# A change to a kernel

A Trainium2 kernel in raw Bass for eight cores. Each change is traced through the code before it is run; then its result is given, and at the end why.

## The inputs

From the reference program:

~~~python
D_MODEL = 2048
BATCH = 1
SEQ = 256
DEPTH = 1
NSA_HEADS = 16
NSA_KV_HEADS = 4
NSA_Q_PER_KV = NSA_HEADS // NSA_KV_HEADS
NSA_HEAD_DIM = 128
CMP_BLOCK = 32
CMP_STRIDE = 16
SLC_BLOCK = 64
SLC_TOP = 16
WINDOW = 512
Q_BLOCK = 128
ROPE_THETA = 500000.0
ROPE_DIM = NSA_HEAD_DIM // 4
SSM_D_INNER = D_MODEL
SSM_HEAD_DIM = 64
SSM_HEADS = SSM_D_INNER // SSM_HEAD_DIM
SSM_GROUPS = 4
SSM_HEADS_PER_GROUP = SSM_HEADS // SSM_GROUPS
SSM_STATE = 128
SSM_CONV = 4
SSM_CHUNK = 128
SSM_CONV_CH = SSM_D_INNER + 2 * SSM_GROUPS * SSM_STATE
PEER_HEADS = 8
PEER_N_KEYS = 128
PEER_N_EXPERTS = PEER_N_KEYS * PEER_N_KEYS
PEER_D_KEY = 256
PEER_TOPK = 16
TOKEN_BLOCK = 128
Q_COLS = NSA_HEADS * NSA_HEAD_DIM
KV_COLS = 3 * 2 * NSA_KV_HEADS * NSA_HEAD_DIM
NSA_GATE_COLS = 3 * NSA_HEADS
Z_COLS = SSM_D_INNER
XBC_COLS = SSM_CONV_CH
DT_COLS = SSM_HEADS
MERGE_COLS = 2 * D_MODEL
IN_SIZES = (Q_COLS, KV_COLS, NSA_GATE_COLS, Z_COLS, XBC_COLS, DT_COLS, MERGE_COLS)
EPS = 1e-6
~~~

The reference program's inputs, by name, type and shape, before any split over the cores:

~~~text
x: float32 [1, 256, 2048]
attn_norm: float32 [1, 2048]
w_in: float32 [1, 2048, 14416]
gate_bias: float32 [1, 2, 2048]
nsa_cmp_pos: float32 [1, 2, 32, 128]
nsa_cmp_w1: float32 [1, 2, 4096, 128]
nsa_cmp_b1: float32 [1, 2, 128]
nsa_cmp_w2: float32 [1, 2, 128, 128]
ssm_conv_w: float32 [1, 4, 3072]
ssm_conv_b: float32 [1, 3072]
ssm_dt_bias: float32 [1, 32]
ssm_a_log: float32 [1, 32]
ssm_d: float32 [1, 32]
ssm_norm: float32 [1, 2048]
w_branch_nsa: float32 [1, 2048, 2048]
w_branch_ssm: float32 [1, 2048, 2048]
w_out: float32 [1, 2048, 2048]
ffn_norm: float32 [1, 2048]
peer_w_q: float32 [1, 2048, 2048]
peer_sub_keys: float32 [1, 8, 2, 128, 128]
peer_u: float32 [1, 16384, 2048]
peer_v: float32 [1, 16384, 2048]
final_norm: float32 [2048]
~~~

## The kernel

This version passes the check below. Parts that the changes do not touch are left out, as marked.

~~~python
from contextlib import ExitStack
import numpy as np
import concourse.bass as bass
from concourse import mybir
from concourse.alu_op_type import AluOpType as ALU
ACT = mybir.ActivationFunctionType
AX = mybir.AxisListType
F32 = mybir.dt.float32
F32R = mybir.dt.float32r
U32 = mybir.dt.uint32
I32 = mybir.dt.int32
I16 = mybir.dt.int16
BF16 = mybir.dt.bfloat16
P = 128
CORES = 8
D = 2048
KT = D // P
S = 256
ST = S // P
OWN = S // CORES
OWN_AT = S - OWN
J = P // OWN
COLS = D // J
EPS = 1e-6
NEG = -1e30
FLOOR = -3.0e38
HEADS, GROUPS, HD = 16, 4, 128
R = HEADS // GROUPS
SCALE = HD ** -0.5
CB, CS = 32, 16
NC = S // CS - CB // CS + 1
GN = GROUPS * NC
ROPE = HD // 4
THETA = 500000.0
SH, SHG, SPD = 32, 8, 64
CONV = 4
X_T, B_T = 16, 4
PH, NKEY, TOPK = 8, 128, 16
PASSES = PH // J
EXPERTS = PASSES * TOPK
PIECE = 2048
# ... lines 42 to 47 stand in the diff
AHEAD = 7
BLOCKS = 5
EQUALS = 4
PICKS = 16
PARTS = 3
AFTER_X = 10
C_IDENT, C_ONES, C_TRI, C_SAME, C_IOTA = 0, P, 2 * P, 3 * P, 4 * P
C_END = C_IOTA + 16
T_MASK, T_CB, T_C01, T_TRI, T_QCOS, T_QSIN = 0, S, S + NC, S + 2 * NC, S + 2 * NC + ST * OWN, \
    S + 2 * NC + ST * OWN + ROPE // 2
T_END = T_QSIN + ROPE // 2
V_AN, V_CW, V_CBI, V_B1, V_POS, V_DTB, V_AL, V_D, V_W2 = 0, 16, 112, 136, 138, 202, 234, 266, 298
V_END = V_W2 + 2 * P
GIVEN = (V_END + T_END + 15) // 16 * 16
O_SN, O_FFN, O_FIN = range(3)
def stream_order():
    of = lambda kind, n=KT: [(kind, i) for i in range(n)]
    def spread_over(heavy, light):
# ... lines 66 to 87 left out
K_AT = {"cmpk": 0, "slck": 4, "wink": 8, "cmpv": 12}
def core_tables(core):
# ... lines 90 to 99 left out
    for st in range(ST):
        at = r[:, None] + st * P
        table[:, T_TRI + st * OWN:T_TRI + (st + 1) * OWN] = (at >= pad) & (at <= OWN_AT + np.arange(OWN)[None, :])
# ... lines 103 to 105 left out
    key_table = np.concatenate([np.tile(np.cos(ang), (2, 1)), np.concatenate([-np.sin(ang), np.sin(ang)])], axis=1)
# ... lines 107 to 110 left out
class Steps:
    def __init__(self, eng, sem):
        self.eng, self.sem, self.n = eng, sem, 0
    def mark(self, ins):
        self.n += 1
        ins.then_inc(self.sem, 1)
    def wait(self):
        self.eng.wait_ge(self.sem, self.n)
    def __call__(self, ins):
        self.mark(ins)
# ... lines 121 to 124 left out
def build(nc, a):
    with ExitStack() as ctx:
        def sb(name, n, dt=F32, stack=ctx):
            return stack.enter_context(nc.sbuf_tensor(name + "_sb", [P, n], dt))
        def sem(name):
            return ctx.enter_context(nc.semaphore(name))
        with ExitStack() as as_rounded:
            ring_lo = sb("ring_lo", SLOTS * PIECE, F32R, as_rounded)
            h_hi = sb("h_hi", KT * S, F32R, as_rounded)
            w_hi = sb("w_hi", 2 * PIECE, F32R, as_rounded)
            h_lo = sb("h_lo", KT * S, F32R, as_rounded)
        ring = sb("ring", SLOTS * PIECE)
        late = sb("late", KT * S)
        equal = [sb(f"equal{n}", 2 * PIECE, BF16) for n in range(EQUALS)]
        h_end = sb("h_end", KT * 64)
        tok = sb("tok", ST * D)
        kT = sb("kT", KT * S)
        mT = sb("mT", ST * SH * OWN)
        vtok = sb("vtok", ST * 2 * 512)
        bT = kT[:, 0:B_T * S]
        conv_buf = sb("conv_buf", 2 * S)
        xs_buf = sb("xs_buf", 2 * S)
        c_T = sb("c_T", GROUPS * OWN)
        q_row, z_row, g0_row, g1_row, sq_row = (sb(n, COLS) for n in ("q_row", "z_row", "g0_row", "g1_row", "sq_row"))
        c_pre = q_row[:, 0:S]
        qT = sb("qT", 512)
        oT = qT
        late_rows = late[:, 0:4 * COLS]
        x2_row, h2_row, fT = (late[:, n * COLS:(n + 1) * COLS] for n in (4, 5, 6))
        kc, vc = sb("kc", GN), sb("vc", GROUPS * HD)
        dtT = conv_buf[:, 0:S]
        hid_row, hid = xs_buf[:, 0:P], xs_buf[:, P:P + 2 * GN]
        const, given = sb("const", C_END), sb("given", GIVEN)
        par, table = given[:, 0:V_END], given[:, V_END:V_END + T_END]
        dt_s = sb("dt_s", 64 * 9)
        key_table, blocks = sb("key_table", 2 * S), sb("blocks", P)
        stat = sb("stat", 160)
        own_x = sb("own_x", COLS)
        pick = g0_row
        id_f, id_low, weight = sb("id_f", EXPERTS), sb("id_low", EXPERTS), sb("weight", EXPERTS)
        rest, count = sb("rest", 2 * EXPERTS), sb("count", EXPERTS)
        v_rows = sb("v_rows", EXPERTS, I32)
        parts = sb("parts", PARTS * EXPERTS, BF16)
# ... lines 168 to 174 stand in the diff
        iota16 = const[:, C_IOTA:C_IOTA + 16]
        own_eye = ident[:, P - OWN:P]
        own_tri = table[:, T_TRI:T_TRI + ST * OWN]
        def own_par(k):
            return late_rows[:, k * COLS:(k + 1) * COLS]
        def slot_ap(n, width=PIECE):
            at = (n % SLOTS) * PIECE
            return ring[:, at:at + width]
        bias_rows = {"mg0": g0_row[0:J, :], "mg1": g1_row[0:J, :]}
        norm_rows = late[0:J, 4 * COLS:7 * COLS]
        own_sums = tok[:, 0:SH * OWN]
        placed = [tok[:, 2048:2048 + CB * GN], vtok[:, 0:CB * GN]]
        probs = [tok[:, b * 512:(b + 1) * 512] for b in range(2)]
        probs_T = [tok[:, 1024 + b * 512:1024 + (b + 1) * 512] for b in range(2)]
        cmp_probs, cmp_probs_T = tok[:, 2048:2048 + GN], tok[:, 2112:2112 + GROUPS * P]
        def sq_pair(c):
            return kT[:, c * 1024:c * 1024 + 512]
        def rot_tmp(n):
            return tok[0:ROPE, (n % 2) * 512:(n % 2 + 1) * 512]
        h_rep = kT[:, 0:D]
        top = kT[:, D:2 * D]
        sub_keys = vtok
        ids_diag = [tok[:, s * 2048:(s + 1) * 2048] for s in range(PASSES)]
        ids_all = mT[:, 0:EXPERTS * P // 2].bitcast(I16)
        unread = top.bitcast(BF16)
        landed = [sem(f"landed{k}") for k in range(SLOTS)]
        gathered = [sem(f"gathered{k}") for k in range(ROUND)]
# ... lines 202 to 204 left out
        v_step, a_step = sem("v_step"), sem("a_step")
        x_in = [sem(f"x_in{c}") for c in range(4)]
        E = {}
        def ev(name):
            if name not in E:
                E[name] = sem(name)
            return E[name]
# ... lines 212 to 214 left out
        def lo_ap(n):
            at = (n % SLOTS) * PIECE
            return ring_lo[:, at:at + PIECE]
        def hi_of(m):
            return w_hi[:, (m % 2) * PIECE:(m % 2 + 1) * PIECE]
# ... lines 220 to 226 left out
        for e in range(EXPERTS):
            gathers.append(("v", e))
            if e + LEAD < EXPERTS:
                gathers.append(("u", e + LEAD))
        def pick_ap(e):
            return pick[:, (e % PICKS) * OWN:(e % PICKS + 1) * OWN]
# ... lines 233 to 235 left out
            return bank[2 + e // BLOCKS][:, (e % BLOCKS) * PARTS * OWN:(e % BLOCKS + 1) * PARTS * OWN]
        def gather_no(kind, e):
            return gathers.index((kind, e))
        def home(m):
            k = m % ROUND
            return slot_ap(N_STREAM + k) if k < SLOTS else (tok[:, 0:PIECE], vtok[:, :])[k - SLOTS]
        def wait_gathered(eng, m):
            eng.wait_ge(gathered[m % ROUND], 16 * (m // ROUND + 1))
        def bank_end(e):
            return (e // BLOCKS + 1) * BLOCKS
        @block.sync
        def _(sp):
            for c in range(4):
                sp.dma_start(tok[:, c * 1024:(c + 1) * 1024], a["x_T"][c]).then_inc(x_in[c], 16)
            for n, (kind, i) in enumerate(STREAM):
                if n >= SLOTS:
                    sp.wait_ge(piece_used, n - SLOTS + 1)
# ... lines 253 to 260 stand in the diff
                pe.wait_ge(landed[n % SLOTS], 16 * (n // SLOTS + 1))
            def wait_bank_read(o):
                if 2 <= o < FIRST_OUT["b"] + 2:
                    pe.wait_ge(tile_kept, o - 1)
                elif o >= 2:
                    pe.wait_ge(ev("conv"), o - 1 - FIRST_OUT["b"])
            def feature_tile(n, kind, i):
                o, m = out_of(kind, i), HEAVY.index((kind, i))
                hi, lo = hi_of(m), lo_ap(n)
                wait_bank_read(o)
                pe.wait_ge(hi_ready, m + 1)
                for part, (w, x) in enumerate(((hi, h_hi), (hi, h_lo), (lo, h_hi))):
                    if m == 0 and part == 1:
                        pe.wait_ge(ev("h_lo"), 4)
                    if part == 2:
                        pe.wait_ge(lo_ready, m + 1)
                    for k in range(KT):
                        if m == 0 and part == 0 and k % 4 == 0:
# ... lines 279 to 304 left out
            def own_piece(n, kind, i, lhs, per=1):
# ... lines 306 to 309 left out
                for k in range(per):
                    kt = i * per + k
                    for j in range(J):
                        at = k * J * cols + j * cols
                        mm = pe.matmul(b[j * OWN:(j + 1) * OWN, 0:cols], lhs(kt), w[:, at:at + cols],
# ... lines 315 to 361 left out
            def w1_piece(n, m):
# ... lines 363 to 366 left out
                for l in range(8):
                    at = m * 8 + l
                    for c in range(2):
                        mm = pe.matmul(bank[7][c * 64:c * 64 + GN, 0:P], placed[c][:, at * GN:(at + 1) * GN],
                                       w[:, (l * 2 + c) * P:(l * 2 + c + 1) * P], start=(at == 0), stop=(at == CB - 1))
# ... lines 372 to 393 left out
            def scores(g):
# ... lines 395 to 397 left out
                for b in range(2):
                    at = (K_AT[("slck", "wink")[b]] + g) * S
                    mm = pe.matmul(bank[4 + g % 2][:, b * S:(b + 1) * S], q_group(g), kT[:, at:at + S],
# ... lines 401 to 414 left out
            def attend(g):
# ... lines 416 to 418 left out
                for b in range(2):
                    for st in range(ST):
                        at = (b * ST + st) * 512 + g * P
                        pe.matmul(o, vtok[:, at:at + P], pt[:, (b * ST + st) * P:(b * ST + st + 1) * P],
# ... lines 423 to 471 left out
            def ssm_out():
# ... lines 473 to 475 left out
                for h in range(SHG):
                    for st in range(ST):
                        for g in range(GROUPS):
                            head = g * SHG + h
                            mm = pe.matmul(bank[7][g * OWN:(g + 1) * OWN, h * SPD:(h + 1) * SPD],
                                           mT[:, st * SH * OWN + head * OWN:st * SH * OWN + (head + 1) * OWN],
                                           tok[:, st * D + head * SPD:st * D + (head + 1) * SPD],
# ... lines 483 to 486 left out
            def turn_own_x(c):
                pe.wait_ge(x_in[c], 16)
                for q in range(KT // J):
                    at = (c * (KT // J) + q) * S
                    mm = pe.matmul(bank[4][c * OWN:(c + 1) * OWN, q * P:(q + 1) * P], tok[:, at + OWN_AT:at + S], ident,
# ... lines 492 to 571 left out
            turn_rows(h2_row, bank[4], ev("yn_turned"))
# ... lines 573 to 582 left out
            join_rows(stat[:, 0:1], bank[6], ev("x2_sum"))
            pe.wait_ge(ev("h2_ready"), 1)
            turn_rows(h2_row, bank[4], ev("h2_turned"))
# ... lines 586 to 595 left out
            for s, kind in enumerate(("wqa", "wqb")):
                for i in range(8):
# ... lines 598 to 600 left out
                    if (kind, i) == ("wqa", 3):
                        for j in range(J):
                            rows = slice(j * OWN, (j + 1) * OWN)
                            pe.matmul(bank[(0, 1, 6, 7)[j]][:, :], same[rows, :], h2_row[rows, :], start=True, stop=True)\
# ... lines 605 to 612 left out
                for c in range(2):
                    for j in range(J):
                        at = ((s * J + j) * 2 + c) * NKEY
                        mm = pe.matmul(bank[5][j * OWN:(j + 1) * OWN, c * NKEY:(c + 1) * NKEY],
                                       qT[:, c * P + j * OWN:c * P + (j + 1) * OWN], sub_keys[:, at:at + NKEY],
                                       start=True, stop=True)
                mm.then_inc(ev("key_scores"), 1)
            pe.wait_ge(ev("h_rep_kept"), J)
            for j in range(J):
                for h in range(2):
                    pe.matmul(bank[h][j * OWN:(j + 1) * OWN, 0:S], ident[:, j * OWN:(j + 1) * OWN],
                              x2_row[:, h * S:(h + 1) * S], start=True, stop=False)
            def push(e):
                pe.wait_ge(ev("equal_made"), e + 1)
                pe.wait_ge(ev("shares_made"), e + 1)
                for later in range(e, SHARED):
                    mm = pe.matmul(sum_ap(later), equal[e % EQUALS][:, (later - e) * P:(later - e + 1) * P], share_ap(e),
                                   start=(e == 0 and later % BLOCKS == 0), stop=True, skip_group_check=True)
                mm.then_inc(ev("pushed"), 1)
            def add_rows(e):
                m = gather_no("v", e)
                wait_gathered(pe, m)
# ... lines 635 to 640 stand in the diff
                mm.then_inc(ev("v_used"), 1)
            spread_ids(1)
            pushes = 0
            for e in range(EXPERTS - 1):
                while pushes < min(e + BLOCKS + min(e // 4, 4), SHARED):
                    push(pushes)
                    pushes += 1
# ... lines 648 to 659 stand in the diff
                pe.wait_ge(ev("x3_sq"), h + 1)
                mm = pe.matmul(bank[6][:, 0:1], same, stat[:, 80 + h:81 + h], start=(h == 0), stop=(h == 1))
                if h == 1:
                    mm.then_inc(ev("x3_sum"), 1)
            pe.wait_ge(ev("picked"), EXPERTS)
            for q in range(QUARTERS):
                last_quarter(q)
            join_half(0)
            join_half(1)
        @block.gpsimd
        def _(pool):
            pool.memset(ones, 1.0).then_inc(ev("shapes_made"), 1)
            pool.wait_ge(ev("shapes_made"), 1)
            pool.affine_select(ident, ones, pattern=[[-1, P]], compare_op=ALU.is_equal, fill=0.0, base=0,
                               channel_multiplier=1).then_inc(ev("shapes_made"), 1)
            pool.affine_select(tri, ones, pattern=[[1, P]], compare_op=ALU.is_ge, fill=0.0, base=0,
                               channel_multiplier=-1).then_inc(ev("shapes_made"), 1)
# ... lines 677 to 685 left out
                                 tok[:, c * 1024:(c + 1) * 1024].rearrange("p (k t) -> p k t", k=4)[:, :, S - 64:S])\
                    .then_inc(ev("h_end"), 1)
            wait_used(pool, "x", X_T - 1)
            pool.dma_start(norm_rows, a["row_par"][:, 2 * COLS:]).then_inc(ev("norms_in"), 16)
            pool.wait_ge(ev("m_ready"), ST)
            pool.dma_start(sub_keys[:, :], a["sub_keys"]).then_inc(ev("sub_keys_in"), 16)
            def wait_home_free(m):
                if m < SLOTS:
                    pool.wait_ge(piece_used, N_STREAM + m - SLOTS + 1)
                elif m == SLOTS:
                    pool.wait_ge(ev("ids_spread"), 4)
                elif m == SLOTS + 1:
                    pool.wait_ge(ev("key_scores"), PASSES)
                else:
                    last_kind, last = gathers[m - ROUND]
                    pool.wait_ge(ev("u_used" if last_kind == "u" else "v_used"), last + 1)
            for m, (kind, e) in enumerate(gathers):
# ... lines 703 to 717 stand in the diff
                                            bass.IndirectOffsetOnAxis(ap=v_rows[:, e:e + 1], axis=0),
                                            bounds_check=NKEY * NKEY - 1, oob_is_err=False)\
                        .then_inc(gathered[m % ROUND], 16)
                else:
                    pool.indirect_dma_start(home(m), None, a["peer_" + kind],
                                            bass.IndirectOffsetOnAxis(ap=expert[:, e:e + 1], axis=0))\
                        .then_inc(gathered[m % ROUND], 16)
        @block.scalar
        def _(act):
            st = Steps(act, a_step)
            act.dma_start(given[:, :], a["given"]).then_inc(ev("given_in"), 16)
            def copy(out, x):
                return act.activation(out, x, ACT.Copy)
            def root(src, count):
                act.wait_ge(ev(src), count)
                act.activation(stat[:, 2:3], stat[:, 1:2], ACT.Sqrt).then_inc(ev(src + "_root"), 1)
            for c in range(4):
# ... lines 735 to 739 left out
            act.activation(mT[:, S:2 * S], mT[:, 0:S], ACT.Sqrt).then_inc(ev("x_root"), 1)
# ... lines 741 to 756 left out
            def keep_tile(kind, i):
# ... lines 758 to 760 left out
                at = (K_AT[kind] + i) * S
                copy(kT[:, at:at + S], bank[out_of(kind, i) % 2][:, 0:S]).then_inc(tile_kept, 1)
# ... lines 763 to 781 left out
            def exp_scores(g):
                act.wait_ge(ev("scored"), g + 1)
                for b in range(2):
                    part = probs[g % 2][:, b * S:(b + 1) * S]
                    act.activation(part, part, ACT.Exp, bias=stat[:, 16 + g * 2 + b:17 + g * 2 + b],
                                   accum_out=stat[:, 32 + g * 2 + b:33 + g * 2 + b]).then_inc(ev("exps"), 1)
# ... lines 788 to 799 left out
            for n, (kind, i) in enumerate(STREAM[:AT["bs", 0]]):
# ... lines 801 to 823 left out
                if (kind, i) == ("slck", 1):
                    act.wait_ge(ev("dt_in"), 1)
                    act.activation(dt_s[:, 192:256], dt_s[:, 128:192], ACT.Exp, scale=-1.0).then_inc(ev("dt_exp"), 1)
# ... lines 827 to 837 left out
                elif (kind, i) == ("wink", 2):
                    act.wait_ge(ev("hid_turned"), 1)
                    for c in range(2):
                        act.activation(hid[:, c * GN:(c + 1) * GN], bank[6][:, c * 64:c * 64 + GN], ACT.Gelu,
                                       bias=par[:, V_B1 + c:V_B1 + c + 1]).then_inc(ev("hid_ready"), 1)
# ... lines 843 to 849 left out
                elif (kind, i) == ("v", 7):
                    act.wait_ge(ev("cmp_scored"), 1)
                    for g in range(GROUPS):
                        part = cmp_probs[:, g * NC:(g + 1) * NC]
                        act.activation(part, part, ACT.Exp, bias=stat[:, 48 + g:49 + g],
                                       accum_out=stat[:, 56 + g:57 + g]).then_inc(ev("cmp_exps"), 1)
# ... lines 856 to 885 left out
            root("y_var", 1)
# ... lines 887 to 891 left out
            root("x2_var", 1)
# ... lines 893 to 903 left out
            for s, kind in enumerate(("wqa", "wqb")):
# ... lines 905 to 910 left out
                if s == 0:
                    act.wait_ge(ev("choice_in"), 1)
                    act.activation(choice_gate[:, 0:TOPK], choice_gate[:, 0:TOPK], ACT.Exp).then_inc(ev("choice_exp"), 1)
# ... lines 914 to 917 left out
            def weight_parts(e):
# ... lines 919 to 921 left out
                act.wait_ge(ev("gates_kept"), e // TOPK + 1)
                st(act.activation(left[0], act_row[:, e:e + 1], ACT.Copy, scale=choice_gate[:, e:e + 1]))
                for n in range(PARTS - 1):
                    st(copy(part(n), left[n]))
                    st(act.activation(left[n + 1], part(n), ACT.Identity, bias=left[n], scale=-1.0))
# ... lines 927 to 929 left out
                n = (SHARED - e) * P
                act.activation(unread[:, 0:n], equal[e % EQUALS][:, 0:n], ACT.Copy, accum_out=count[:, e:e + 1])\
                   .then_inc(ev("counted"), 1)
            def weigh(e):
                act_of(e)
                if e < SHARED:
                    weight_parts(e)
            for e in range(4):
                weigh(e)
            act.wait_ge(ev("choice_in"), 2)
            act.activation(choice_gate[:, TOPK:2 * TOPK], choice_gate[:, TOPK:2 * TOPK], ACT.Exp)\
               .then_inc(ev("choice_exp"), 1)
            weigh(4)
            weigh(5)
            keep_ids(1)
            weigh(6)
            for e in range(SHARED):
# ... lines 947 to 958 stand in the diff
            def inverse_root(var, root, tmp, out):
                st(v.reciprocal(out, root))
                st(v.tensor_tensor(tmp, out, out, ALU.mult))
                st(v.tensor_tensor(tmp, tmp, var, ALU.mult))
                st(v.tensor_scalar(tmp, tmp, -0.5, 1.5, ALU.mult, ALU.add))
                st(v.tensor_tensor(out, out, tmp, ALU.mult))
            def row_rstd(total, n, name):
                v.tensor_scalar(stat[:, 1:2], total, 1.0 / n, EPS, ALU.mult, ALU.add).then_inc(ev(name), 1)
                v.wait_ge(ev(name), 1)
                v.wait_ge(ev(name + "_root"), 1)
                inverse_root(stat[:, 1:2], stat[:, 2:3], stat[:, 3:4], stat[:, 4:5])
            v.memset(hid_row[:, :], 0.0).then_inc(ev("hid_cleared"), 1)
            v.wait_ge(ev("shapes_made"), 2)
            st(v.tensor_reduce(same[:, 0:OWN], ident.rearrange("p (j t) -> p t j", j=J), AX.X, ALU.add))
            v.tensor_copy(same[:, OWN:P].rearrange("p (j t) -> p j t", j=J - 1),
                          same[:, 0:OWN].unsqueeze(1).broadcast_to([P, J - 1, OWN])).then_inc(ev("same_made"), 1)
            for c in range(4):
                v.wait_ge(ev("sq_ready"), c + 1)
                v.tensor_tensor(sq_pair(c), sq_pair(c), kT[:, c * 1024 + 512:(c + 1) * 1024], ALU.add)\
# ... lines 978 to 980 left out
                for k in range(4 * c, 4 * c + 4):
                    st.mark(v.tensor_scalar(tok[:, k * S:(k + 1) * S], tok[:, k * S:(k + 1) * S],
# ... lines 983 to 985 left out
            v.tensor_scalar(mT[:, 0:S], bank[7][:, 0:S], 1.0 / D, EPS, ALU.mult, ALU.add).then_inc(ev("x_var"), 1)
# ... lines 987 to 990 left out
            def split_h(c):
                v.wait_ge(ev("h_hi"), c + 1)
                at = slice(c * 1024, (c + 1) * 1024)
                v.tensor_tensor(h_lo[:, at], tok[:, at], h_hi[:, at].bitcast(F32), ALU.subtract).then_inc(ev("h_lo"), 1)
# ... lines 995 to 1009 left out
            def dt_bias():
                v.wait_ge(ev("dt_turned"), 1)
                st(v.tensor_tensor(by_tile(dt), by_tile(bank[4][:, 0:64]),
                                   par[:, V_DTB:V_DTB + SH].unsqueeze(1).broadcast_to([P, ST, SH]), ALU.add))
                st(v.tensor_scalar(s_, dt, -1.0, None, ALU.mult))
                v.tensor_tensor(mag, dt, s_, ALU.max).then_inc(ev("dt_in"), 1)
            def softplus():
                v.wait_ge(ev("dt_exp"), 2)
                st(v.tensor_scalar(s_, u, 2.0, None, ALU.add))
# ... lines 1019 to 1021 left out
                st(v.tensor_scalar(acc, s2, 1.0 / 17, 1.0 / 15, ALU.mult, ALU.add))
                for k in (13, 11, 9, 7, 5, 3, 1):
                    st(v.tensor_tensor(acc, acc, s2, ALU.mult))
                    st(v.tensor_scalar(acc, acc, 1.0 / k, None, ALU.add))
                st.mark(v.tensor_tensor(acc, acc, s_, ALU.mult))
                st.mark(v.tensor_scalar(dt, dt, 0.0, None, ALU.max))
                st(v.tensor_scalar(neg_a, neg_a, -1.0, None, ALU.mult))
                st(v.scalar_tensor_tensor(dt, acc, 2.0, dt, ALU.mult, ALU.add))
# ... lines 1030 to 1042 left out
            def segments():
                v.wait_ge(ev("own_acs"), 1)
                for t in range(ST):
                    for half in range(2):
                        h0 = half * SH // 2
                        at = t * SH * OWN + half * 512
                        st.mark(v.tensor_tensor(
                            mT[:, at:at + 512].rearrange("p (h t) -> p h t", h=SH // 2),
# ... lines 1051 to 1060 left out
            def rope_k(n):
# ... lines 1062 to 1076 left out
                st.mark(v.tensor_tensor(two(other), two(other), over(key_table[0:ROPE, S:2 * S]), ALU.mult))
                st(v.tensor_tensor(two(k), two(k), over(key_table[0:ROPE, 0:S]), ALU.mult))
                v.tensor_tensor(k, k, other, ALU.add).then_inc(ev("k_roped"), 1)
            def place(c):
# ... lines 1081 to 1087 left out
                for r in range(CB // CS):
                    pos = par[:, V_POS + c * CB + r * CS:V_POS + c * CB + (r + 1) * CS]
                    for g in range(GROUPS):
                        ins = v.tensor_tensor(out[:, r * CS:(r + 1) * CS, g, :], chunks[:, :, g, r:r + NC],
                                              pos.unsqueeze(2).broadcast_to([P, CS, NC]), ALU.add)
                ins.then_inc(ev("placed"), 1)
            def rope_q():
# ... lines 1095 to 1099 left out
                tmp = sq_row[:, 0:4 * R * half].rearrange("p (n r d) -> p n r d", n=4, r=R)
                cos, sin = (table[:, c:c + half].unsqueeze(1).broadcast_to([P, R, half]) for c in (T_QCOS, T_QSIN))
                for n, (x, f) in enumerate(((x1, cos), (x2, sin), (x2, cos), (x1, sin))):
                    st.mark(v.tensor_tensor(tmp[:, n], x, f, ALU.mult))
                st.wait()
                st.mark(v.tensor_tensor(x1, tmp[:, 0], tmp[:, 1], ALU.subtract))
                v.tensor_tensor(x2, tmp[:, 2], tmp[:, 3], ALU.add).then_inc(ev("q_roped"), 1)
# ... lines 1107 to 1111 left out
            def cmp_score():
                v.wait_ge(ev("cmp_scores"), 1)
                c3 = cmp_probs.rearrange("p (g n) -> p g n", g=GROUPS)
                st(v.scalar_tensor_tensor(c3, bank[7][:, 0:GN].rearrange("p (g n) -> p g n", g=GROUPS), SCALE,
                                          table[:, T_CB:T_CB + NC].unsqueeze(1).broadcast_to([P, GROUPS, NC]),
                                          ALU.mult, ALU.add))
                v.tensor_reduce(stat[:, 48:52], c3, AX.X, ALU.max, negate=True).then_inc(ev("cmp_scored"), 1)
            def cmp_prob():
# ... lines 1120 to 1122 left out
                st(v.reciprocal(stat[:, 64:68], stat[:, 56:60]))
                st(v.tensor_tensor(stat[:, 64:68], stat[:, 64:68],
                                   gate[:, 0:12].rearrange("p (g b) -> p b g", b=3)[:, 0], ALU.mult))
                st(v.tensor_tensor(c3, c3, table[:, T_C01:T_C01 + NC].unsqueeze(1).broadcast_to([P, GROUPS, NC]), ALU.mult))
                v.tensor_tensor(c3, c3, stat[:, 64:68].unsqueeze(2).broadcast_to([P, GROUPS, NC]), ALU.mult)\
                 .then_inc(ev("cmp_probs"), 1)
            def score(g):
# ... lines 1130 to 1133 left out
                st(v.scalar_tensor_tensor(p3, bank[4 + g % 2][:, :].rearrange("p (b s) -> p b s", b=2), SCALE,
                                          table[:, T_MASK:T_MASK + S].unsqueeze(1).broadcast_to([P, 2, S]),
                                          ALU.mult, ALU.add))
                v.tensor_reduce(stat[:, 16 + 2 * g:18 + 2 * g], p3, AX.X, ALU.max, negate=True).then_inc(ev("scored"), 1)
            def prob(g):
                v.wait_ge(ev("exps"), 2 * g + 2)
                w = stat[:, 72 + 2 * g:74 + 2 * g]
                st(v.reciprocal(w, stat[:, 32 + 2 * g:34 + 2 * g]))
# ... lines 1142 to 1144 left out
            def conv(tile, n, o):
# ... lines 1146 to 1152 left out
                st(v.tensor_scalar(out, u[:, 0:S], w(CONV - 1), par[:, V_CBI + tile:V_CBI + tile + 1], ALU.mult, ALU.add))
                for back in range(1, CONV):
                    ins = v.scalar_tensor_tensor(out[:, back:S], u[:, 0:S - back], w(CONV - 1 - back), out[:, back:S],
                                                 ALU.mult, ALU.add)
# ... lines 1157 to 1159 left out
            def conv_c():
                v.wait_ge(ev("c_turned"), 1)
                for g in range(GROUPS):
                    tile = X_T + B_T + g
                    out, at = c_T[:, g * OWN:(g + 1) * OWN], (g % 2) * P + (g // 2) * 64 + OWN
                    w = lambda tap: par[:, V_CW + tile * CONV + tap:V_CW + tile * CONV + tap + 1]
                    st(v.tensor_scalar(out, bank[4][:, at:at + OWN], w(CONV - 1), par[:, V_CBI + tile:V_CBI + tile + 1],
                                       ALU.mult, ALU.add))
                    for back in range(1, CONV):
                        st(v.scalar_tensor_tensor(out, bank[4][:, at - back:at - back + OWN], w(CONV - 1 - back), out,
                                                  ALU.mult, ALU.add))
                v.nop().then_inc(ev("c_conv"), 1)
                v.nop().then_inc(ev("c_conv_in"), 1)
            def mixing():
# ... lines 1174 to 1181 left out
                st.mark(v.tensor_tensor(heads(skip, 0), own_eye.unsqueeze(1).broadcast_to([P, SH, OWN]),
                                        par[:, V_D:V_D + SH].unsqueeze(2).broadcast_to([P, SH, OWN]), ALU.mult))
                for t in range(ST):
                    m = mT[:, t * SH * OWN:(t + 1) * SH * OWN].rearrange("p (g h t) -> p g h t", g=GROUPS, h=SHG)
                    ins = v.tensor_tensor(m, m, cb[:, t * P:(t + 1) * P].rearrange("p (g t) -> p g t", g=GROUPS)
# ... lines 1187 to 1192 left out
                v.tensor_tensor(last, last, skip, ALU.add).then_inc(ev("m_ready"), 1)
# ... lines 1194 to 1251 left out
            st(v.tensor_tensor_reduce(out=sq_row[:, :], in0=z_row[:, :], in1=z_row[:, :], scale=1.0, scalar=0.0,
                                      op0=ALU.mult, op1=ALU.add, accum_out=stat[:, 0:1]))
            row_rstd(stat[:, 0:1], COLS, "y_var")
            v.wait_ge(ev("norm_kept"), 3)
            v.scalar_tensor_tensor(h2_row, z_row[:, :], stat[:, 4:5], own_par(O_SN), ALU.mult, ALU.mult)\
# ... lines 1257 to 1261 left out
            v.tensor_tensor(g1_row[:, :], g1_row[:, :], g0_row[:, :], ALU.add).then_inc(ev("merged"), 1)
            wait_product(v, "wo")
            v.wait_ge(ev("own_x_kept"), 1)
            v.tensor_tensor(x2_row, own_bank("wo")[:, :], own_x[:, :], ALU.add).then_inc(ev("x2_ready"), 1)
            v.wait_ge(ev("x2_ready"), 1)
            v.tensor_tensor_reduce(out=sq_row[:, :], in0=x2_row, in1=x2_row, scale=1.0, scalar=0.0,
                                   op0=ALU.mult, op1=ALU.add, accum_out=stat[:, 0:1]).then_inc(ev("x2_sq"), 1)
            v.wait_ge(ev("x2_sum"), 1)
            row_rstd(bank[6][:, 0:1], D, "x2_var")
            v.scalar_tensor_tensor(h2_row, x2_row, stat[:, 4:5], own_par(O_FFN), ALU.mult, ALU.mult)\
# ... lines 1272 to 1277 left out
            paf, pbf = top[:, 1696:1712], top[:, 1712:1728]
            key0, key1, total = top[:, 1728:1744], top[:, 1744:1760], top[:, 1760:1761]
            mat = lambda x: x.rearrange("p (k a) -> p k a", k=TOPK)
            rows = lambda x: x.unsqueeze(2).broadcast_to([P, TOPK, TOPK])
            cols = lambda x: x.unsqueeze(1).broadcast_to([P, TOPK, TOPK])
            def best_keys(s):
# ... lines 1284 to 1289 left out
                for x, y, val, at in halves:
                    st.mark(v.max(val[:, 0:8], x))
                st.wait()
                v.nop(nofuse=True)
                for x, y, val, at in halves:
                    st.mark(v.max_index(at[:, 0:8], val[:, 0:8], x))
                    st.mark(v.match_replace(y, val[:, 0:8], x, FLOOR))
                st.wait()
                v.nop(nofuse=True)
                for x, y, val, at in halves:
                    st.mark(v.max(val[:, 8:16], y))
                st.wait()
                v.nop(nofuse=True)
                for x, y, val, at in halves:
                    st.mark(v.max_index(at[:, 8:16], val[:, 8:16], y))
                st.wait()
                v.nop(nofuse=True)
            def best_pairs():
                st.apart(v.tensor_tensor(mat(cand), rows(sv[:, 0:16]), cols(sv[:, 16:32]), ALU.add))
                st.mark(v.tensor_copy(sif, si))
                st.apart(v.max(best[:, 0:8], cand))
                st.mark(v.max_index(pos[:, 0:8], best[:, 0:8], cand))
# ... lines 1312 to 1314 left out
                st.mark(v.tensor_scalar(pa, pos, 4, None, ALU.logical_shift_right))
                st(v.tensor_scalar(pb, pos, 15, None, ALU.bitwise_and))
                st.mark(v.tensor_copy(paf, pa))
                st(v.tensor_copy(pbf, pb))
            def experts_of(s):
                both = ((paf, eq, key0), (pbf, eq2, key1))
                for place_, e, _ in both:
                    st.mark(v.tensor_tensor(mat(e), rows(place_), cols(iota16), ALU.is_equal))
                st.wait()
                for c, (_, e, _) in enumerate(both):
                    st.mark(v.tensor_tensor(mat(e), mat(e), cols(sif[:, c * 16:(c + 1) * 16]), ALU.mult))
                st.wait()
                for _, e, key in both:
                    st.mark(v.tensor_reduce(key, mat(e), AX.X, ALU.add))
                st.wait()
                v.scalar_tensor_tensor(expert[:, s * TOPK:(s + 1) * TOPK], key0, float(NKEY), key1, ALU.mult, ALU.add)\
                 .then_inc(ev("expert_ready"), 1)
                st(v.scalar_tensor_tensor(id_f[:, s * TOPK:(s + 1) * TOPK], key0, float(NKEY), key1, ALU.mult, ALU.add))
# ... lines 1333 to 1338 stand in the diff
                g = choice_gate[:, s * TOPK:(s + 1) * TOPK]
                v.tensor_scalar(g, best, best[:, 0:1], None, ALU.subtract).then_inc(ev("choice_in"), 1)
                v.wait_ge(ev("choice_exp"), s + 1)
                st(v.tensor_reduce(total, g, AX.X, ALU.add))
                st(v.reciprocal(total, total))
                v.tensor_scalar(g, g, total, None, ALU.mult).then_inc(ev("gates_kept"), 1)
                v.wait_ge(ev("gates_kept"), s + 1)
            def diag_of_ids(s):
                ids = id_f[:, s * TOPK:(s + 1) * TOPK]
                st.mark(v.tensor_scalar(id_low[:, s * TOPK:(s + 1) * TOPK], ids, float(NKEY * NKEY), None, ALU.subtract))
                v.tensor_tensor(ids_diag[s].rearrange("p (k q) -> p k q", k=TOPK),
                                ident.unsqueeze(1).broadcast_to([P, TOPK, P]), ids.unsqueeze(2).broadcast_to([P, TOPK, P]),
                                ALU.mult).then_inc(ev("ids_diag"), 1)
            def compare(e):
                if e == 0:
                    v.wait_ge(ev("ids_kept"), 4 * PASSES)
                if e >= EQUALS:
                    v.wait_ge(ev("pushed"), e - EQUALS + 1)
# ... lines 1357 to 1361 left out
            def row_or_none(e):
                v.wait_ge(ev("counted"), e + 1)
                v.scalar_tensor_tensor(v_rows[:, e:e + 1], count[:, e:e + 1], float(NKEY * NKEY), id_low[:, e:e + 1],
                                       ALU.mult, ALU.add).then_inc(ev("v_rows_ready"), 1)
# ... lines 1366 to 1373 left out
            def pick_sum(e):
                v.wait_ge(ev("pushed"), bank_end(e))
                v.wait_ge(ev("counted"), e + 1)
                if e >= PICKS:
                    v.wait_ge(ev("v_used"), e - PICKS + 1)
                st(v.tensor_reduce(pick_ap(e), sum_ap(e).rearrange("p (n t) -> p t n", n=PARTS), AX.X, ALU.add))
                v.scalar_tensor_tensor(pick_ap(e), count[:, e:e + 1].broadcast_to([P, OWN]), 1.0, pick_ap(e),
                                       ALU.is_equal, ALU.mult).then_inc(ev("picked"), 1)
            def choose(s):
                best_keys(s)
                best_pairs()
                experts_of(s)
            def u_dot(e):
                m = gather_no("u", e)
                wait_gathered(v, m)
                v.tensor_tensor_reduce(out=home(m), in0=home(m), in1=h_rep, scale=1.0, scalar=0.0,
                                       op0=ALU.mult, op1=ALU.add, accum_out=dot[:, e:e + 1]).then_inc(ev("u_used"), 1)
            def pick_own(e):
                v.wait_ge(ev("acted"), e + 1)
                if e >= PICKS:
                    v.wait_ge(ev("v_used"), e - PICKS + 1)
# ... lines 1395 to 1400 stand in the diff
            u_dot(0)
            u_dot(1)
            best_keys(1)
            u_dot(2)
            best_pairs()
            u_dot(3)
            experts_of(1)
            diag_of_ids(1)
            u_dot(4)
            u_dot(5)
            u_dot(6)
            for e in range(SHARED):
                compare(e)
                if e + AHEAD < EXPERTS:
                    u_dot(e + AHEAD)
                share_out(e)
                row_or_none(e)
                if e >= BLOCKS:
                    pick_sum(e - BLOCKS)
            for e in range(SHARED - BLOCKS, SHARED):
                pick_sum(e)
            for e in range(SHARED, EXPERTS):
                pick_own(e)
            for h in range(2):
                v.wait_ge(ev("x3_sq"), h + 1)
# ... lines 1426 to 1439 stand in the diff
    return w.reshape(KT // per, per, P, -1).transpose(0, 2, 1, 3).reshape(KT // per, P, -1)
def columns(x):
    return x.reshape(-1, P).T
def spread(x):
    return np.broadcast_to(x, (P, x.shape[-1]))
def lay_out(x, attn_norm, w_in, gate_bias, nsa_cmp_pos, nsa_cmp_w1, nsa_cmp_b1, nsa_cmp_w2, ssm_conv_w, ssm_conv_b,
            ssm_dt_bias, ssm_a_log, ssm_d, ssm_norm, w_branch_nsa, w_branch_ssm, w_out, ffn_norm, peer_w_q,
            peer_sub_keys, peer_u, peer_v, final_norm):
    at = np.cumsum([0, HEADS * HD, 6 * GROUPS * HD, 3 * HEADS, D, (X_T + 2 * B_T) * P, SH, 2 * D])
    q, kv, gates, z, xbc, dt, merge = (w_in[0][:, at[n]:at[n + 1]] for n in range(7))
    branch = lambda b, c: kv[:, (b * 2 + c) * GROUPS * HD:(b * 2 + c + 1) * GROUPS * HD]
    gates = gates.reshape(D, GROUPS, R, 3).transpose(0, 2, 1, 3).reshape(D, 3 * HEADS)
    cw = ssm_conv_w[0].reshape(CONV, X_T + 2 * B_T, P)
    par = np.concatenate([
        columns(attn_norm[0]), cw.transpose(2, 1, 0).reshape(P, -1), columns(ssm_conv_b[0]), nsa_cmp_b1[0].T,
        nsa_cmp_pos[0].transpose(2, 0, 1).reshape(P, 2 * CB), spread(ssm_dt_bias[0]), spread(ssm_a_log[0]),
        spread(ssm_d[0]), nsa_cmp_w2[0].transpose(1, 0, 2).reshape(P, 2 * P)], axis=1)
    assert par.shape[1] == V_END
    shared = {
        "small": row_tiles(np.concatenate([dt, gates], axis=1), KT),
# ... lines 1460 to 1462 left out
        "w1": nsa_cmp_w1[0].reshape(2, 4, 8, P, P).transpose(1, 3, 2, 0, 4).reshape(4, P, PIECE),
        "x": feature_tiles(xbc[:, 0:X_T * P]), "b": feature_tiles(xbc[:, X_T * P:(X_T + B_T) * P]),
        "c": row_tiles(xbc[:, (X_T + B_T) * P:], 4),
        "q": row_tiles(q, 1), "z": row_tiles(z, 1), "mg0": row_tiles(merge[:, 0:D], 1), "mg1": row_tiles(merge[:, D:], 1),
        "bn": row_tiles(w_branch_nsa[0], 1), "bs": row_tiles(w_branch_ssm[0], 1), "wo": row_tiles(w_out[0], 1),
        "wqa": row_tiles(peer_w_q[0][:, 0:D // 2], 2), "wqb": row_tiles(peer_w_q[0][:, D // 2:], 2),
        "peer_u": peer_u[0],
        "peer_v": peer_v[0].reshape(-1, J, QUARTERS, P).transpose(0, 2, 1, 3).reshape(-1, D),
        "sub_keys": peer_sub_keys[0].transpose(3, 0, 1, 2).reshape(P, 2 * PH * NKEY),
        "blocks": (np.arange(J)[:, None] == np.arange(P)[None, :] // OWN).astype(np.float32),
        "row_par": np.concatenate([p.reshape(J, COLS) for p in (gate_bias[0, 0], gate_bias[0, 1], ssm_norm[0], ffn_norm[0],
                                                                final_norm)], axis=1),
# ... lines 1475 to 1477 left out
    for core in range(CORES):
        table, key_table = core_tables(core)
        seen = np.concatenate([np.zeros((OWN_AT - core * OWN, D), np.float32), x[0][:(core + 1) * OWN]])
        each.append({"x": np.ascontiguousarray(seen.T.reshape(4, KT // 4, P, S).transpose(0, 2, 1, 3).reshape(4, P, KT // 4 * S)),
                     "given": np.pad(np.concatenate([par, table], axis=1), ((0, 0), (0, GIVEN - V_END - T_END))),
# ... lines 1483 to 1485 left out
def kernel(**inputs):
# ... lines 1487 to 1492 left out
    a.update({n: d[n] for n in ("given", "peer_u", "peer_v", "sub_keys", "row_par", "key_table", "blocks")})
# ... lines 1494 to 1497 left out
    out = [r.results[c]["out"].reshape(J, OWN, COLS).transpose(1, 0, 2).reshape(OWN, D) for c in range(CORES)]
    return np.ascontiguousarray(np.concatenate(out))[None]
~~~

## The check

Each version is built for the chip and then run in the instruction-level simulator with its race detector on. The run must end, and the outputs must be finite and agree with the reference within bounds. A version can fail by a data race, a semaphore race, a deadlock, NaN or inf, wrong values, a read of memory that it has not written, or a refusal by the build. The simulator fills memory that was never written with NaN and refuses most reads of bytes that still belong to an earlier tile.

## Change 1, to the kernel above

~~~diff
--- before.py
+++ after.py
@@ -42,6 +42,7 @@
 SLOTS = 9
 SMALL = SH + 3 * HEADS
 QUARTERS, QUARTER = 4, 512
+HALF = PIECE // 2
 SHARED = EXPERTS - 2
 ROUND = 11
 LEAD = 16
@@ -168,7 +169,7 @@
         shares = sb("shares", 4 * PARTS * OWN, BF16)
         tri_short = sb("tri_short", P, BF16)
         gate = sb("gate", 64)
-        expert, last_rows = sb("expert", EXPERTS, I32), sb("last_rows", QUARTERS, I32)
+        expert, last_rows = sb("expert", EXPERTS, I32), sb("last_rows", QUARTERS + 2, I32)
         dot, act_row, choice_gate = sb("dot", EXPERTS), sb("act_row", EXPERTS), sb("choice_gate", EXPERTS)
         bank = [ctx.enter_context(nc.psum_tensor(f"bank{i}", [P, 512], F32)) for i in range(8)]
         ident, ones, tri, same = (const[:, c:c + P] for c in (C_IDENT, C_ONES, C_TRI, C_SAME))
@@ -253,8 +254,8 @@
                 width = KT * SMALL if kind == "small" else PIECE
                 sp.dma_start(slot_ap(n, width), a[kind][i]).then_inc(landed[n % SLOTS], 16)
             sp.wait_ge(ev("out_ready"), 1)
-            sp.dma_start(a["out"], h2_row).then_inc(ev("stored"), 16)
-            sp.wait_ge(ev("stored"), 16)
+            sp.dma_start(a["out"][:, 0:S], h2_row[:, 0:S]).then_inc(ev("stored"), 16)
+            sp.wait_ge(ev("stored"), 32)
         @block.tensor
         def _(pe):
             def use_piece(n):
@@ -635,6 +636,8 @@
                 pe.wait_ge(ev("picked"), e + 1)
                 by_block = home(m).rearrange("p (h q j c) -> p h j q c", h=2, q=2, j=J)
                 for h in range(2):
+                    if (e, h) == (EXPERTS - 2, 1):
+                        wait_gathered(pe, m + 1)
                     for j in range(J):
                         mm = pe.matmul(bank[h][j * OWN:(j + 1) * OWN, 0:S].rearrange("p (q c) -> p q c", q=2),
                                        pick_ap(e), by_block[:, h, j], start=False, stop=False)
@@ -648,12 +651,12 @@
                 add_rows(e)
             def last_quarter(q):
                 e = EXPERTS - 1
-                m = gather_no("v", e)
-                wait_gathered(pe, m + q)
+                m = gather_no("v", e) + 1 + q
+                wait_gathered(pe, m)
                 for j in range(J):
                     at = q * QUARTER + j * P
                     mm = pe.matmul(bank[q // 2][j * OWN:(j + 1) * OWN, (q % 2) * P:(q % 2 + 1) * P],
-                                   pick_ap(e), home(m)[:, at:at + P],
+                                   pick_ap(e), home(gather_no("v", e))[:, at:at + P],
                                    start=False, stop=(q % 2 == 1))
                 mm.then_inc(ev("quarter_done"), 1)
             def join_half(h):
@@ -703,15 +706,23 @@
                 if kind == "u" and e % TOPK == 0:
                     pool.wait_ge(ev("expert_ready"), e // TOPK + 1)
                 wait_home_free(m)
-                if (kind, e) == ("v", EXPERTS - 1):
+                if (kind, e) == ("v", EXPERTS - 2):
+                    pool.wait_ge(ev("last_rows_ready"), 1)
+                    for h in range(2):
+                        if h > 0:
+                            wait_home_free(m + h)
+                        pool.indirect_dma_start(home(m)[:, h * HALF:(h + 1) * HALF], None,
+                                                a["peer_v"].rearrange("e (h c) -> (e h) c", h=2),
+                                                bass.IndirectOffsetOnAxis(ap=last_rows[:, QUARTERS + h:QUARTERS + h + 1], axis=0))\
+                            .then_inc(gathered[(m + h) % ROUND], 16)
+                elif (kind, e) == ("v", EXPERTS - 1):
                     pool.wait_ge(ev("last_rows_ready"), 1)
                     for q in range(QUARTERS):
-                        if q > 0:
-                            wait_home_free(m + q)
+                        wait_home_free(m + 1 + q)
                         pool.indirect_dma_start(home(m)[:, q * QUARTER:(q + 1) * QUARTER], None,
                                                 a["peer_v"].rearrange("e (q c) -> (e q) c", q=QUARTERS),
                                                 bass.IndirectOffsetOnAxis(ap=last_rows[:, q:q + 1], axis=0))\
-                            .then_inc(gathered[(m + q) % ROUND], 16)
+                            .then_inc(gathered[(m + 1 + q) % ROUND], 16)
                 elif kind == "v" and e < SHARED:
                     pool.wait_ge(ev("v_rows_ready"), e + 1)
                     pool.indirect_dma_start(home(m), None, a["peer_v"],
@@ -947,12 +958,16 @@
                 count_equal(e)
                 if e + AHEAD < EXPERTS:
                     weigh(e + AHEAD)
+            act.wait_ge(ev("eps_made"), 1)
             act.activation(stat[:, 5:6], ones[:, 0:1], ACT.Sqrt)
             for h in range(2):
                 act.wait_ge(ev("quarter_done"), 2 * h + 2)
                 act.activation(sq_row[:, h * S:(h + 1) * S], bank[h][:, 0:S], ACT.Square,
                                accum_out=stat[:, 80 + h:81 + h]).then_inc(ev("x3_sq"), 1)
-            root("x3_var", 1)
+            act.wait_ge(ev("x3_sum"), 1)
+            act.activation(stat[:, 2:3], bank[6][:, 0:1], ACT.Sqrt, bias=stat[:, 6:7], scale=1.0 / D).then_inc(ev("x3_root"), 1)
+            act.wait_ge(ev("out_ready"), 2)
+            act.dma_start(a["out"][:, S:2 * S], h2_row[:, S:2 * S]).then_inc(ev("stored"), 16)
         @block.vector
         def _(v):
             st = Steps(v, v_step)
@@ -1333,6 +1348,10 @@
                 if s == PASSES - 1:
                     st(v.scalar_tensor_tensor(total, key0[:, TOPK - 1:TOPK], float(NKEY), key1[:, TOPK - 1:TOPK],
                                               ALU.mult, ALU.add))
+                    st(v.scalar_tensor_tensor(pbf[:, 0:1], key0[:, TOPK - 2:TOPK - 1], float(NKEY),
+                                              key1[:, TOPK - 2:TOPK - 1], ALU.mult, ALU.add))
+                    for h in range(2):
+                        v.tensor_scalar(last_rows[:, QUARTERS + h:QUARTERS + h + 1], pbf[:, 0:1], 2.0, float(h), ALU.mult, ALU.add)
                     for q in range(QUARTERS):
                         ins = v.tensor_scalar(last_rows[:, q:q + 1], total, float(QUARTERS), float(q), ALU.mult, ALU.add)
                     ins.then_inc(ev("last_rows_ready"), 1)
@@ -1395,6 +1414,7 @@
                 v.tensor_scalar(pick_ap(e), same[:, 0:OWN], act_row[:, e:e + 1],
                                 choice_gate[:, e:e + 1], ALU.mult, ALU.mult).then_inc(ev("picked"), 1)
             st.mark(v.tensor_copy(tri_short[:, :], tri))
+            v.memset(stat[:, 6:7], EPS).then_inc(ev("eps_made"), 1)
             choose(0)
             diag_of_ids(0)
             v.wait_ge(ev("h_rep_kept"), J)
@@ -1426,14 +1446,15 @@
                 st.mark(v.tensor_tensor(x2_row[:, h * S:(h + 1) * S], bank[h][:, 0:S], own_par(O_FIN)[:, h * S:(h + 1) * S],
                                         ALU.mult))
             v.wait_ge(ev("x3_sum"), 1)
-            v.tensor_scalar(stat[:, 1:2], bank[6][:, 0:1], 1.0 / D, EPS, ALU.mult, ALU.add).then_inc(ev("x3_var"), 1)
-            v.wait_ge(ev("x3_var"), 1)
-            v.wait_ge(ev("x3_var_root"), 1)
+            st(v.tensor_scalar(stat[:, 1:2], bank[6][:, 0:1], 1.0 / D, EPS, ALU.mult, ALU.add))
+            v.wait_ge(ev("x3_root"), 1)
             var, y, tmp = stat[:, 1:2], stat[:, 4:5], stat[:, 3:4]
             st(v.reciprocal(y, stat[:, 2:3]))
             st(v.scalar_tensor_tensor(tmp, y, var, y, ALU.mult, ALU.mult))
             st(v.tensor_scalar(tmp, tmp, -0.5, 1.5, ALU.mult, ALU.add))
-            v.tensor_scalar(h2_row, x2_row, y, tmp, ALU.mult, ALU.mult).then_inc(ev("out_ready"), 1)
+            for h in range(2):
+                v.tensor_scalar(h2_row[:, h * S:(h + 1) * S], x2_row[:, h * S:(h + 1) * S], y, tmp, ALU.mult, ALU.mult)\
+                 .then_inc(ev("out_ready"), 1)
 def feature_tiles(w):
     return w.reshape(KT, P, -1, P).transpose(2, 1, 0, 3).reshape(-1, P, KT * P)
 def row_tiles(w, per):
~~~

### Trace

1. The hunks, in order.
 - `HALF = PIECE // 2` = 1024.
 - `last_rows` grows from 4 to 6 int32 columns.
 - SP stores only columns 0:256 of `h2_row` and waits for `stored` 32.
 - `add_rows(30)` gets a second wait, `wait_gathered(pe, m + 1)`, before its half h=1.
 - `last_quarter` waits on m+1+q, but still reads the home of v31.
 - Pool fetches v30 as two halves on `gathered[(m + h) % ROUND]`, and v31's quarters move to `m + 1 + q`.
 - ACT waits `eps_made`, takes the last square root straight from `bank[6][:, 0:1]` with bias `stat[:, 6:7]`, and stores the second half.
 - DVE computes two more row ids through `pbf[:, 0:1]`, writes epsilon with a memset, reads `bank[6]` after `x3_sum`, and writes the output in two halves.

2. Constants. OWN = 32, J = 4, PASSES = 2, EXPERTS = 32, SHARED = 30, ROUND = 11, LEAD = 16. The start of `gathers` is left out. The printed loop appends v e and then u e+16, and every u must appear, so 16 u entries come first. Then v e sits at 16+2e for e < 16 and at 32+e afterwards: v30 is m=62 and v31 is m=63.

3. Space. The SBUF tensors add up to 73728 (ring) + 16384 + 32768 + 4096 + 16384 + 16384 + 8192 + 8192 and the smaller ones, 211648 bytes before the change. The `as_rounded` tensors, released earlier, take 73728 + 3·16384 = 122880 bytes, no more than the ring, late and equal space. After the change the sum is 211656 of about 208 KiB (224 KiB less the 16 KiB scratch). Eight more bytes fit with about 1,100 spare.

4. Do the gather semaphores count right? v30 h=0 uses m=62: semaphore 7, wait 16·(5+1) = 96, and entries 7, 18, 29, 40, 51, 62 make six. Its h=1 uses number 63: semaphore 8, entries 8, 19, 30, 41, 52, 63, so 96.
 The quarters use 64..67: semaphores 9, 10, 0, 1 with waits 96, 96, 112, 112. Semaphore 0 has 0, 11, 22, 33, 44, 55, 66, seven increments; 1 has seven likewise. No two gathers share an expected value.

5. Can an increment overtake an earlier one on those semaphores? Pool runs `wait_home_free(62)` (gathers[51] = v19, `v_used` ≥ 20), then 63 (v20, ≥ 21), and 64..67 (v21..v24, ≥ 22..25). Each asks for a completed use of the semaphore's previous gather. None of them depends on v30 or v31, so no cycle arises; `last_rows_ready` was raised in `experts_of(1)`.

6. Is a home overwritten too early? Home 62 is slot 7 of the round, home 63 slot 8. The loop top still calls `wait_home_free(m)` for 63 before the quarters, so v20's reads of that home are finished. The two halves of v30 both land in `home(62)`, columns 0:1024 and 1024:2048.
 PE's `by_block` splits 2048 as (h 2, q 2, j 4, c 128), so h=0 covers exactly 0:1024 and is read after number 62; h=1 is read after the new wait on 63. `last_quarter` reads `home(63)` after 64+q.

7. Are the row ids right? `peer_v` viewed as (e h) c has 32768 rows of 1024. The id is 2·expert + h with expert = key0·128 + key1 at index TOPK-2 = 14 of pass 1, expert 30. The maximum 32767 is in bounds and exact in fp32. Host column order (q j c) makes a half equal two quarters.

8. Does reuse of `pbf` break anything? Its last reader, the `is_equal` of `experts_of`, is followed by `st.wait()`. The new write is wrapped in `st(...)`, so the `last_rows` reads see it. The two h writes carry no increment of their own, and the q=3 write raises `last_rows_ready`. VectorE is a strict FIFO, and each new output starts in the same quadrant, so the pipeline flush stated by the Trainium skill for VectorE puts the increment after both.
 ACT later overwrites top 0:1920 through `unread`, after `counted`'s producer `compare(0)`, which DVE issues after `experts_of(1)`. The lines of `count_equal` that wait are left out; `total` in the same span lives longer than `pbf`.

9. Epsilon. `stat[:, 6:7]` is written by the memset with `eps_made`, and ACT waits for 1 before use. No printed line uses column 6 otherwise. The bias is an fp32 `[128, 1]` SBUF operand and the scale an immediate, both legal for an activation.

10. Output. DVE increments `out_ready` twice in order; SP waits 1 and reads 0:256, ACT waits 2 and reads 256:512. Each DMA adds 16 to `stored`, and 32 needs both completely. The inputs `y` and `tmp` are behind `st` waits. `x3_var` and `x3_var_root` go and `x3_root` and `eps_made` come, so the semaphore count is unchanged.

11. Who reads bank 6 after `x3_sum`? ACT runs `act.wait_ge(ev("x3_sum"), 1)` and then an activation with `bank[6][:, 0:1]` as input. DVE runs `v.wait_ge(ev("x3_sum"), 1)` and then `st(v.tensor_scalar(stat[:, 1:2], bank[6][:, 0:1], ...))`. Both depend on PE's single increment. DVE's next wait, `x3_root`, stands after its own read, so it orders nothing here, and ACT waits on no DVE increment between. The two reads touch the same column on all four quadrants.

12. Does a read against a read matter? The Trainium skill's PSUM page says any two engines on one bank and quadrant at once raise `PSUM_COLLISION`, ScalarE-read with VectorE-read included, and that colliding readers mostly get wrong data. Before the change `x3_var` and `x3_var_root` made ACT read `stat[:, 1:2]`, and only DVE touched bank 6. Printed neighbours keep such pairs apart: DVE multiplies from `bank[h]` only after `x3_sq`, ACT's read of that bank. So nothing closes this one.

13. Could timing separate the reads? DVE first multiplies from bank 1 after `x3_sq` 2, while PE's small matmul leads to `x3_sum`. That may shift one read, but no semaphore fixes it.

14. Weighing. The gathers, row ids, store split and epsilon hold by count. The fault left is the unordered pair of bank 6 reads on ACT and DVE, a PSUM bank conflict. What stays uncertain is whether the detector counts two reads as a conflict. The forecast is a data race at bank 6 after `x3_sum`.

Verdict before the run: it fails with a data race (chance of passing: 40 in 100).

### Result

The version failed with a data race.

~~~text
PsumBankConflict: PSUM bank conflict (core 0): Activation READ(bank6) and the earlier DVE READ(bank6) both use PSUM bank 6, partitions 0-31, and nothing orders them: the earlier instruction is DVE instruction #646 and engine Activation is only synchronized with DVE instructions through #643.
Prior Instruction I-7180 : DVE TensorScalarPtr wait:S[x3_sum]>=1 out=[dt.float32@stat_sb_set+1:[[160, 128], [1, 1]]] in=[dt.float32@bank6_set:[[512, 128], [1, 1]], 0.00048828125, 0.000001] op0=AluOpType.mult reverse0=False op1=AluOpType.add reverse1=False apply_transpose=False is_tensor_scalar_addr=False is_scalar_tensor_tensor=False is_tensor_tensor_scan=False negate_second_output=False  update:S[v_step]++1
Current Instruction I-5857 : ACT Activation wait:S[x3_sum]>=1 out=[dt.float32@stat_sb_set+2:[[160, 128], [1, 1]]] in=[dt.float32@bank6_set:[[512, 128], [1, 1]], dt.float32@stat_sb_set+6:[[160, 128], [1, 1]], 0.00048828125, 0] func=ActivationFunctionType.Sqrt  update:S[x3_root]++1
~~~

## Trying a fix

Steps 11 and 12 found this. I-5857 (Activation) and I-7180 (DVE #646) each wait only for `x3_sum` before reading bank 6; Activation is synchronized with DVE only through #643. Moving DVE's existing `x3_root` wait before its read orders the pair and keeps ACT's direct root.

~~~diff
--- before.py
+++ after.py
@@ -1447,6 +1447,6 @@
                                         ALU.mult))
             v.wait_ge(ev("x3_sum"), 1)
+            v.wait_ge(ev("x3_root"), 1)
             st(v.tensor_scalar(stat[:, 1:2], bank[6][:, 0:1], 1.0 / D, EPS, ALU.mult, ALU.add))
-            v.wait_ge(ev("x3_root"), 1)
             var, y, tmp = stat[:, 1:2], stat[:, 4:5], stat[:, 3:4]
             st(v.reciprocal(y, stat[:, 2:3]))
~~~

The `x3_root` increment sits on ACT's activation, so DVE's read of bank 6 follows ACT's completed read. ACT waits for no later DVE step before that increment, so no cycle arises. No semaphore count or space total changes, and `st` still orders `stat[:, 1:2]` before its use. What remains is a fault hidden behind this one, in the two output stores or a left-out use of `stat` column 6; both look sound in the printed lines. Chance of passing: 91 in 100.

The patched version passed the check.

The pass confirms that DVE's bank 6 read, now behind `x3_root`, is ordered after ACT's read; the patched version was not run on a chip. The patch cures the fault and keeps ACT's direct root. It gives up the overlap of DVE's variance with that root. The `x3_sum` wait just above is now redundant, since `x3_root` implies it. The run reported no other fault.

## Why change 1 failed

The rule that decides comes from the Trainium skill's PSUM page: two engines on one bank and quadrant conflict, two reads included. Before the change, `x3_var` and `x3_var_root` sent ACT to `stat[:, 1:2]`, so only DVE read the bank here.

On a chip the page gives `PSUM_COLLISION`, status 1004 and mostly wrong data whenever the two accesses overlap. Whether these one-column reads would meet in time was not run.

The trace in hindsight. Step 11 decided it. The result settles step 14's doubt, since the checker does count two reads as a conflict.

Step 8 is false in "`counted`'s producer `compare(0)`": `counted` is raised by ACT's own activation that writes `unread`. Step 8 also rests "puts the increment after both" on the VectorE flush, which the VectorE skill page calls "a start-to-start gap, **not** a data-visibility fence"; the page does not support that closing. The same-quadrant premise also points the other way: on that page a changed start quadrant is what holds an instruction, and a next op that is not held starts earlier. It further rests on left-out lines of `count_equal`.

Step 12's "only DVE touched bank 6" holds for readers in this tail only: PE writes the bank, and ACT's earlier Gelu reads it.

Recounted and standing: the eight added bytes, the gather waits 96 and 112, `v_used` 20 to 25, row 32767. The patched version passed with these parts of the change in place, but no run tested any of them alone.

To carry over. When a change lets a second engine read a PSUM value directly instead of through SBUF, check that a semaphore orders its read against any other engine's access, read or write, to that bank in the same quadrant; a shared wait on the producer does not.
